# A change to a kernel

A Trainium2 kernel in Tile. Each change is traced through the code before it is run; then its result is given, and at the end why.

## The inputs

From the reference program:

~~~python
D_MODEL = 1024
BATCH = 1
SEQ = 2048
DEPTH = 1
CHUNK = 64
BAND_PREV = 8
BAND = (BAND_PREV + 1) * CHUNK
REL_CLIP = 256
N_REL = REL_CLIP + CHUNK
W_A = D_MODEL // 2
HEAD_A = 64
H_A = W_A // HEAD_A
W_B = D_MODEL // 2
HEAD_B = 64
H_B = W_B // HEAD_B
DECAY_LORA = 64
A_LORA = 64
GATE_LORA = 128
D_FF = 4 * D_MODEL
ATT_COLS = 3 * W_A
RWKV_COLS = 3 * W_B + DECAY_LORA + A_LORA + GATE_LORA
GATE_COLS = 2 * D_MODEL
IN_COLS = ATT_COLS + RWKV_COLS + GATE_COLS
RMS_EPS = 1e-6
GN_EPS = HEAD_B * 1e-5
NEG_INF = -1e30
kernel_name = "chunked_attn_rwkv7_gated_hybrid"
_drawn_inputs = setup_inputs
def setup_inputs(seed: int = 0) -> dict:
    key = jax.random.key(seed)
    ks = jax.random.split(key, 24)
    L = DEPTH
    def nrm(k, shape, scale):
        return jax.random.normal(k, shape, jnp.float32) * scale
    return {
        "x": nrm(ks[0], (BATCH, SEQ, D_MODEL), 1.0),
        "pre_mix_g": 1.0 + nrm(ks[1], (L, D_MODEL), 0.05),
        "w_in": nrm(ks[2], (L, D_MODEL, IN_COLS), D_MODEL ** -0.5),
        "gate_bias": nrm(ks[3], (L, GATE_COLS), 0.1),
        "rel_bias": nrm(ks[4], (L, H_A, N_REL), 0.5),
        "shift_mu": jax.random.uniform(ks[5], (L, RWKV_COLS), jnp.float32),
        "w0": jax.random.uniform(ks[6], (L, W_B), jnp.float32, -5.0, 0.5),
        "w2": nrm(ks[7], (L, DECAY_LORA, W_B), 0.1),
        "a0": nrm(ks[8], (L, W_B), 0.1),
        "a2": nrm(ks[9], (L, A_LORA, W_B), A_LORA ** -0.5),
        "g2": nrm(ks[10], (L, GATE_LORA, W_B), GATE_LORA ** -0.5),
        "k_k": 0.85 + nrm(ks[11], (L, W_B), 0.05),
        "k_a": 1.0 + nrm(ks[12], (L, W_B), 0.05),
        "r_k": nrm(ks[13], (L, H_B, HEAD_B), 0.1),
        "ln_x_w": 1.0 + nrm(ks[14], (L, W_B), 0.05),
        "ln_x_b": nrm(ks[15], (L, W_B), 0.05),
        "proj_a": nrm(ks[16], (L, W_A, D_MODEL), W_A ** -0.5),
        "proj_b": nrm(ks[17], (L, W_B, D_MODEL), W_B ** -0.5),
        "w_out": nrm(ks[18], (L, D_MODEL, D_MODEL), D_MODEL ** -0.5),
        "post_mix_g": 1.0 + nrm(ks[19], (L, D_MODEL), 0.05),
        "pre_ffn_g": 1.0 + nrm(ks[20], (L, D_MODEL), 0.05),
        "w_up": nrm(ks[21], (L, D_MODEL, D_FF), D_MODEL ** -0.5),
        "w_down": nrm(ks[22], (L, D_FF, D_MODEL), D_FF ** -0.5),
        "post_ffn_g": 1.0 + nrm(ks[23], (L, D_MODEL), 0.05),
    }
def setup_inputs(seed=0):
    import zlib
    import numpy as np
    out = dict(_drawn_inputs(seed))
    spreads = {}
    factors = {}
    for name, (base, spread) in spreads.items():
        noise = np.random.default_rng([zlib.crc32(name.encode()), seed]).standard_normal(out[name].shape)
        drawn = base * np.exp(spread * noise) if base else spread * noise
        out[name] = __import__('jax').numpy.asarray(drawn.astype(out[name].dtype))
    for name, factor in factors.items():
        out[name] = (out[name] * factor).astype(out[name].dtype)
    return out
~~~

## The kernel

This version passes the check below. Parts that the changes do not touch are left out, as marked.

~~~python
import math
from contextlib import ExitStack
from itertools import chain
import concourse.bass as bass
import concourse.tile as tile
from concourse import mybir
from concourse.masks import make_identity
F32 = mybir.dt.float32
BF16 = mybir.dt.bfloat16
F32R = mybir.dt.float32r
AF = mybir.ActivationFunctionType
ALU = mybir.AluOpType
AX = mybir.AxisListType
PSUM = bass.MemoryType.PSUM
DRAM = bass.MemoryType.DRAM
P = 128
D = 1024
KB = D // P
FF = 4096
HW = 512
NP = 4
G = 512
GT = G // P
C = 64
# ... lines 25 to 51 left out
    "bk30": 474,
    "bo3": 474,
    "x0": 440,
    "z0": 48, "a0": 48, "ss0": 110, "v0": 110, "bk00": 131, "bk01": 131, "bo0": 131, "at0": 131, "A00": 146, "A01": 146,
    "z1": 146, "a1": 146, "ss1": 227, "v1": 227, "w0": 227, "bk10": 240, "bk11": 240, "bo1": 246, "at1": 240,
    "A10": 258, "A11": 258, "z2": 290, "a2": 290, "w1": 290,
    "ss2": 350, "v2": 350, "bk20": 384, "bk21": 384, "bo2": 390, "at2": 545, "A20": 396, "A21": 396,
    "z3": 404, "a3": 404, "w2": 545, "t10": 440, "ss3": 456, "v3": 474, "t20": 456, "ug0": 470, "ug1": 470,
    "at3": 600, "w3": 600,
    "yt10": 600, "yt11": 600, "t11": 626, "t21": 639, "ug2": 652, "ug3": 652,
}
BANKS = {
    **{f"bk{p}{h}": "r" for p in range(2) for h in range(2)}, "A01": "r", "A11": "r",
# ... lines 65 to 70 stand in the diff
GATE0 = 1536 + 1792
def advance(steps, n=None):
    while n is None or n > 0:
        if next(steps, steps) is steps:
            return
        n = n and n - 1
class Block:
    def __init__(self, tc, a, out):
        self.tc, self.nc, self.a, self.out = tc, tc.nc, a, out
        self.S = a["x"].shape[0]
        self.NG = self.S // G
    def load_raw(self, src, k, n):
        raw = self.wp.tile([P, k, n], F32, tag="raw", name="wraw")
        self.nc.sync.dma_start(raw, src)
        return raw
    def wsplit(self, src, tag, k, n, bufs=2, lower=None):
# ... lines 87 to 89 left out
        hi = w.tile([P, k, n], F32R, tag=tag + "h", bufs=bufs, name="whi")
        lo = w.tile([P, k, n], F32R, tag=tag + "l", bufs=bufs, name="wlo")
        self.split(hi, lo, raw, lower)
        return hi, lo
    def split(self, hi, lo, src, lower=None):
        high = self.high = self.nc.scalar.copy(hi, src)
        lower = lower or self.nc.vector
        self.low = lower.tensor_tensor(lo, src, hi.bitcast(F32), ALU.subtract).ins
        return high.ins
    def mm3(self, ps, terms, by_part=False):
        nc = self.nc
        n, last, mm = 0, 3 * len(terms) - 1, []
        pairs = [((lh, rh), (lh, rl), (ll, rh)) for lh, ll, rh, rl in terms]
        for l, r in chain(*(zip(*pairs) if by_part else pairs)):
            mm.append(nc.tensor.matmul(ps, l, r, start=n == 0, stop=n == last).ins)
            n += 1
        return mm
    def queue_behind(self, ins, first):
        info = mybir.DependencyInfo(mybir.DependencyClass.NoSync, mybir.DependencyReason.DATA)
        self.tc.add_manual_dep(ins, first.name, info, reason="order of TensorE's queue")
    def place(self, mm, n):
        self.places.append((mm.ins, n))
# ... lines 112 to 114 left out
    def bank_of(self, name):
        pool, tag = {"a": (self.pa, "a"), "r": (self.pr, "wus"), "y": (self.py, "y")}[BANKS.get(name, "a")]
        return lambda shape, label: pool.tile(shape, F32, tag=tag, name=label)
    def placed(self):
        for ins, n in self.places:
            self.queue_behind(ins, self.dl[n])
    def w_in(self, col):
        return self.a["w_in"][col // P].rearrange("p (k n) -> p k n", k=KB)
    def follow(self):
        for ins, done in zip((self.high.ins, self.low), self.emptied[-3] if len(self.emptied) > 2 else ()):
            if done is not None:
                self.queue_behind(ins, done.ins)
    def dense(self, col):
        first = bool(self.raws)
        wh, wl = self.wsplit(self.w_in(col), "w", KB, P, lower=self.nc.gpsimd if first else None)
        if first:
            n = 1 - len(self.raws)
            self.queue_behind(self.high.ins, self.highs[n])
        self.follow()
        ps = self.pd.tile([P, G], F32, tag="d", name="psd")
        terms = [(wh[:, k], wl[:, k], self.h[0][:, k], self.h[1][:, k]) for k in range(KB)]
        if first:
            pairs = [(u, h) for u, _, h, _ in terms] + [(v, h) for _, v, h, _ in terms] + [(u, l) for u, _, _, l in terms]
            self.mm = [
                self.nc.tensor.matmul(ps, l, r, start=n == 0, stop=n == len(pairs) - 1).ins
                for n, (l, r) in enumerate(pairs)
            ]
            self.queue_behind(self.mm[0], self.last_idle)
            if self.idle is not None:
                for i in range(BETWEEN):
                    self.queue_behind(self.mm[i + 1], self.idle(1, self.mm[i]))
                self.idle = None
        else:
            self.mm = self.mm3(ps, terms, True)
        self.dl += self.mm
        return ps
    def rstd(self, pool, ssq, scale, eps, post=None):
        nc = self.nc
        v = pool.tile([P, 1], F32, tag="rs_v", bufs=4, name="rs_v")
        v_ins = nc.gpsimd.tensor_scalar(v, ssq, scale, eps, ALU.mult, ALU.add)
        r = pool.tile([P, 1], F32, tag="rs_r", bufs=4, name="rs_r")
        r_ins = nc.gpsimd.tensor_tensor(r, v, self.nhalf[:, 0:1], ALU.pow)
        self.roots = v_ins.ins, r_ins.ins
        if post is not None:
            r2 = pool.tile([P, 1], F32, tag="rs_p", bufs=4, name="rs_p")
            nc.gpsimd.tensor_scalar(r2, r, post, None, ALU.mult)
            r = r2
        return r
    def gain(self, pool, src, name, bufs=1):
        t = pool.tile([P, D], F32, tag="gain", bufs=bufs, name=name)
        self.gained = self.nc.sync.dma_start(t, src[None, :].to_broadcast((P, D))).ins
        return t
    def constants(self, ctx, mixing):
        tc, nc, a = self.tc, self.nc, self.a
        keep = ctx.enter_context(tc.tile_pool(name="const", bufs=1))
        cp = mixing.enter_context(tc.tile_pool(name="mconst", bufs=1, side="right"))
        dp = ctx.enter_context(tc.tile_pool(name="scratch", bufs=1, space=DRAM))
        nrow = sum(n for _, n in ROWS)
        self.cst = cp.tile([P, nrow], F32, name="cst")
        nc.sync.dma_start(self.cst, a["cst"])
        off, at = {}, 0
# ... lines 176 to 179 left out
        self.ident = keep.tile([P, P], F32, name="ident")
        make_identity(nc, self.ident)
# ... lines 182 to 195 left out
        for h in range(2):
            nc.vector.tensor_copy(self.id64[h * C : h * C + C], self.ident[h * C : h * C + C, h * C : h * C + C])
        self.cmat = cp.tile([P, P], F32, name="cmat")
        nc.vector.scalar_tensor_tensor(
            self.cmat, self.bones.bitcast(F32), -1.0 / C, self.ident, op0=ALU.mult, op1=ALU.add
        )
        self.masks = cp.tile([P, 2, C], F32, name="masks")
        for t, op in ((self.masks[:, 1], ALU.is_gt), (self.masks[:, 0], ALU.is_ge)):
            nc.vector.memset(t, 1.0)
            for h in range(2):
                sl = t[h * C : h * C + C]
                nc.gpsimd.affine_select(
                    sl, sl, [[1, C]], op, 0.0, base=0, channel_multiplier=-1
# ... lines 209 to 214 left out
        self.st = [cp.tile([P, C], F32, name=f"st{p}") for p in range(NP)]
        for t in self.st:
# ... lines 217 to 220 left out
        with tc.tile_pool(name="setup", bufs=1, side="right") as sp:
            eye = sp.tile([2, 32, 16], F32, name="eye")
            nc.vector.memset(eye, 1.0)
            nc.gpsimd.affine_select(
                eye, eye, [[1, 32], [-2, 16]], ALU.is_equal, 0.0, base=0, channel_multiplier=-1
# ... lines 226 to 228 left out
            for x in ("w2", "a2"):
                raw2.append(sp.tile([P, HW], F32, name="raw2"+x))
                for h in range(2):
                    nc.sync.dma_start(raw2[-1][h * C : h * C + C], a[x])
            behind = lambda x: self.queue_behind(x.ins, self.last_low)
            for par in range(2):
                r = slice(par * C, par * C + C)
                nc.scalar.copy(self.wh[par], raw2[par])
                o = slice(C - par * C, P - par * C)
                nc.vector.memset(self.wl[par][o].bitcast(F32), 0.0)
                behind(nc.vector.tensor_tensor(
                    self.wl[par][r], raw2[par][r], self.wh[par][r].bitcast(F32), ALU.subtract
# ... lines 241 to 249 left out
        def derived(name, src, n, s1, s2=None):
            t = cp.tile([P, n], F32, name=name)
            if s2 is None:
                nc.vector.tensor_scalar(t, src, s1, None, ALU.mult)
            else:
                nc.vector.tensor_scalar(t, src, s1, s2, ALU.mult, ALU.add)
# ... lines 256 to 286 left out
    def alloc_h(self):
        hi = self.hp.tile([P, KB, G], F32R, tag="hh", name="hh")
        lo = self.hp.tile([P, KB, G], F32R, tag="hl", name="hl")
        return hi, lo
    def first_norm(self, sp, pt):
# ... lines 292 to 294 left out
        for t in range(GT):
            xs.append(sp.tile([P, D], F32, tag="x", bufs=GT, name="x"))
# ... lines 297 to 303 left out
        last = None
        def turn(n, behind=None):
            nonlocal last
            for i in range(n):
# ... lines 308 to 314 left out
                last = mm
# ... lines 316 to 324 left out
        first = self.scaled
# ... lines 326 to 332 left out
    def next_norm(self, g, sp, pt):
        pin, dma = self.tc.keep_in_program_order, self.nc.sync.dma_start
        xs = []
        def load(t):
            xs.append(sp.tile([P, D], F32, tag="x", bufs=2, name="x"))
# ... lines 338 to 359 left out
    def bank(self, pt):
# ... lines 361 to 381 left out
    def lower(self, ks, behind=None):
        hi, lo = self.h
# ... lines 384 to 391 left out
        ps = self.dense(RW0 + blk * P)
# ... lines 393 to 396 left out
        self.emptied.append((nc.scalar.activation(out, ps, AF.Copy, scale=self.omu[:, blk : blk + 1]), None))
# ... lines 398 to 402 left out
    def lora_wa(self, g):
        nc, lp = self.nc, self.lp
        rows = [slice(0, C), slice(C, P)]
# ... lines 406 to 408 left out
        self.lo = []
        for par in range(2):
# ... lines 411 to 416 left out
        ps = self.bank_of("za"[par] + str(p))([P, G], ("ps_z", "ps_a")[par])
        pc = slice(p * P, (p + 1) * P)
        mm = self.nc.tensor.matmul(ps, self.wh[par][:, pc], self.lo[par], start=True, stop=False)
# ... lines 420 to 430 left out
        nc.scalar.activation(lg, lg, AF.Tanh, scale=0.5)
# ... lines 432 to 434 left out
    def rwkv_pre(self, g, p, rp, NA, out, between):
        nc = self.nc
        pc = slice(p * P, (p + 1) * P)
        col = slice(p, p + 1)
# ... lines 439 to 466 left out
        nc.scalar.activation(Ei, cum, AF.Exp, scale=-1.0)
# ... lines 468 to 473 left out
        nc.scalar.activation(sq, k, AF.Square, scale=self.kk[:, col])
        pss = self.bank_of(f"ss{p}")([P, GT, 2], "ps_ss")
# ... lines 476 to 485 left out
        for par in range(2):
# ... lines 487 to 496 left out
        nc.scalar.activation(tk, ta, AF.Identity, scale=self.hka[:, col], bias=self.c1[:, col])
# ... lines 498 to 502 left out
        for par in range(2):
            rw = slice(par * C, par * C + C)
# ... lines 505 to 541 left out
        for h in range(2):
            cs = slice(h * 4, h * 4 + 4)
            pst = self.bank_of(f"bk{p}{h}")([P, 4, 2, C], "ps_bk")
# ... lines 545 to 559 left out
        for h in range(2):
            bank = self.bank_of(f"A{p}{h}")
            both = [bank([P, 4, P], "ps_A") for _ in range(2)]
            for j in range(4):
                c = h * 4 + j
                for par, psA in enumerate(both):
                    rw = slice(par * C, par * C + C)
# ... lines 567 to 579 left out
        for par in range(2):
# ... lines 581 to 614 left out
        for par in range(2):
# ... lines 616 to 618 left out
        for par in range(2):
            nc.gpsimd.tensor_copy(XT[par * C : par * C + 32, :, :, 0:32], XD[par * C : par * C + 32])
        self.X1, self.XT, self.Z = X1, XT, XZ[:, 1]
    def rwkv_blocks(self, Rs, b):
        nc, X1, XT = self.nc, self.X1, self.XT
        first, second = [], []
        Z = self.Z
        parts = [(slice(r, r + 32), slice(r + 32, r + C)) for r in (0, C)]
        ps = self.pa.tile([P, 2, NC, 32], F32, tag="a", name="ps_t1")
# ... lines 628 to 633 left out
        for lo, hi in parts:
            nc.scalar.copy(Z[hi], ps[hi])
        ps = self.pa.tile([P, 2, NC, 32], F32, tag="a", name="ps_t2")
# ... lines 637 to 643 left out
        for lo, hi in parts:
# ... lines 645 to 647 left out
    def rwkv_turn(self, p, AR):
        nc = self.nc
        rows = [slice(0, C), slice(C, P)]
        WA = self.xp.tile([P, NC, 2, C], F32, tag="WA", name="WA")
        ps = self.bank_of(f"at{p}")([P, 4, P], "ps_at")
# ... lines 653 to 656 left out
        for par in range(2):
# ... lines 658 to 660 left out
    def rwkv_values(self, p, R):
        nc = self.nc
        SV, BR, WA = (R[x] for x in ("SV", "BR", "WA"))
        rows = [slice(0, C), slice(C, P)]
        ps = self.bank_of(f"w{p}")([P, NC, C], "ps_w")
        for c in range(NC):
            for par in range(2):
                ow = rows[1 - par]
# ... lines 669 to 672 left out
    def rwkv_trans(self, b, Rs):
        nc, xp = self.nc, self.xp
        rows = [slice(0, C), slice(C, P)]
        halves = [slice(0, 4), slice(4, 8)]
        banks = ((self.pa, "a"), (self.pr, "wus"))
        for q, R in enumerate(Rs):
            XT, WA, SV = (R[x] for x in ("XT", "WA", "SV"))
            GT = R["GT"] = xp.tile([P, NC, C], F32, tag="GT", name="GT")
# ... lines 681 to 693 left out
        for q, R in enumerate(Rs):
            AR, SV, GT, BR = (R[x] for x in ("AR", "SV", "GT", "BR"))
            pool, tag = banks[q]
            TQ = R["TQ"] = xp.tile([P, NC, 2, C], F32, tag="TQ", name="TQ")
            for h, cs in enumerate(halves):
                ps = pool.tile([P, 4, 2, C], F32, tag=tag, name="ps_tq")
                for j in range(4):
                    c = h * 4 + j
                    for par in range(2):
                        nc.tensor.matmul(
                            ps[rows[par], j], GT[rows[par], c], BR[rows[par], c, par, 0:2], start=True, stop=True
                        )
                nc.vector.tensor_tensor(
                    TQ[:, cs, 0], ps[:, :, 0], self.id64[:, None, :].to_broadcast((P, 4, C)), ALU.add
                )
                nc.vector.tensor_tensor(TQ[:, cs, 1], ps[:, :, 1], AR[:, 0, cs], ALU.add)
            Y = R["Y"] = self.py.tile([P, NC, C], F32, tag="y", name="ps_y")
            for c in range(NC):
                for par in range(2):
                    nc.tensor.matmul(Y[rows[par], c], BR[:, c, par, 1], SV[:, c, par], start=c == 0, stop=False)
            S0 = R["S0"] = xp.tile([P, NC, C], F32, tag="GT", name="S0")
            ps = self.pa.tile([P, NC, C], F32, tag="a", name="ps_s0")
            for c in range(NC):
                for par in range(2):
                    nc.tensor.matmul(ps[rows[par], c], BR[:, c, par, 0], SV[:, c, par], start=True, stop=True)
            nc.vector.tensor_tensor(S0, ps, R["gC"][:, :, None].to_broadcast((P, NC, C)), ALU.mult)
            R["ST"] = xp.tile([P, NC - 1, C], F32, tag="ST", name="ST")
            yield
    def rwkv_chunk(self, p, c, R):
        nc = self.nc
        TQ, ST, Y = (R[x] for x in ("TQ", "ST", "Y"))
        S = self.st[p] if c == 0 else ST[:, c - 1]
        ps = self.pr.tile([P, C], F32, tag="wus", name="ps_st")
        rows = [slice(0, C), slice(C, P)]
        for r in rows:
            mm = nc.tensor.matmul(ps[r], TQ[r, c, 0], S[r], start=True, stop=True)
            if r.start == 0:
                self.pin(mm, f"st{p}{c}")
        for r in rows:
            nc.tensor.matmul(Y[r, c], TQ[r, c, 1], S[r], start=False, stop=c == NC - 1)
        nc.vector.scalar_tensor_tensor(
            ST[:, c] if c < NC - 1 else self.st[p], ps, R["gC"][:, c : c + 1], R["S0"][:, c],
            op0=ALU.mult, op1=ALU.add,
        )
    def rwkv_post(self, p, R):
        nc = self.nc
        pc = slice(p * P, (p + 1) * P)
        col = slice(p, p + 1)
# ... lines 742 to 745 left out
        nc.vector.tensor_reduce(var, yq, AX.X, ALU.add)
        nc.gpsimd.tensor_scalar(var, var, 1.0 / C, GN_EPS, ALU.mult, ALU.add)
# ... lines 748 to 750 left out
        nc.vector.tensor_tensor(yn, Y, rs[:, :, None].to_broadcast((P, NC, C)), ALU.mult)
# ... lines 752 to 756 left out
        for h in range(2):
            ps = self.pr.tile([C, 4, P], F32, tag="wus", name="ps_yt")
            for j in range(4):
                mm = nc.tensor.transpose(ps[:, j], yn[:, h * 4 + j], self.ident)
                if j == 0:
                    self.pin(mm, f"yt{p}{h}")
            cs = slice(h * 4, h * 4 + 4)
            nc.scalar.activation(
                yf3[0:C, cs], ps[:, :, 0:C], AF.Identity, scale=self.gw[0:C, col], bias=self.gb[0:C, col]
            )
            nc.scalar.activation(
                yf3[C:P, cs], ps[:, :, C:P], AF.Identity, scale=self.gwo[:, col], bias=self.gbo[:, col]
            )
        self.tc.keep_in_program_order(nc.vector.tensor_tensor(yf, yf, bv, ALU.add))
        ps = self.py.tile([P, G], F32, tag="y", name="ps_g")
        mm = self.mm3(ps, [(*(x[:, pc] for x in self.g2), *self.lg)])
        if f"g{p}" in PINS:
            self.places.append((mm[0], PINS[f"g{p}"]))
        nc.vector.tensor_tensor(yf, yf, ps, ALU.mult)
        nc.gpsimd.dma_start(self.yd[p], yf)
    def gate(self, i):
        nc = self.nc
        ps = self.dense(GATE0 + i * P)
        t = self.sp.tile([P, G], F32, tag="gate", bufs=2, name="gate")
        self.emptied.append((nc.scalar.activation(t, ps, AF.Tanh, scale=0.5, bias=self.hgb[:, i : i + 1]), None))
        nc.scalar.dma_start(self.gd[i], t)
    def phase_rwkv(self, g, quads):
        tc = self.tc
        with ExitStack() as ctx:
            def pool(name, bufs, **kw):
                return ctx.enter_context(tc.tile_pool(name=name, bufs=bufs, reuse_waits="tile", **kw))
            rp = pool("rw", 3)
# ... lines 789 to 793 left out
            self.pa = pool("rwpa", 2, space=PSUM)
            self.pr = pool("rwpr", 2, space=PSUM)
            self.py = pool("rwpy", 2, space=PSUM)
# ... lines 797 to 855 left out
            def load(b):
                sums.append(next(quads)(b))
                advance(sums[-1], 1)
            for i in range(3):
# ... lines 860 to 864 left out
                elif i == 1:
# ... lines 866 to 872 left out
            load([self.tmp("cmb") for _ in range(4)])
            ops = chain(*sums)
            for i in range(19):
                advance(rec, 1)
                if i == 1:
                    load([self.tmp("cmb") for _ in range(4)])
# ... lines 879 to 887 left out
            gate()
            advance(sums[-1], 2)
            post = [self.rwkv_post(2 + q, nxt[q]) for q in range(2)]
            for p in post:
                advance(p, 1)
            gate(LAST)
            for p in post:
                advance(p)
            gate(2 * KB)
            self.placed()
    def recurrence(self, b, Rs):
        for c in range(NC):
            for q in range(2):
                self.rwkv_chunk(2 * b + q, c, Rs[q])
            yield
    def att_pair(self, g, p, beside):
        nc, ap = self.nc, self.ap
        rows = [slice(0, C), slice(C, P)]
        first, lastg = g == 0, g == self.NG - 1
        KK = ap.tile([P, 2, 2, G], F32R, tag="KK", name="KK")
        VV = ap.tile([P, 2, GT, 2, 2, C], F32R, tag="VV", name="VV")
        if not first:
# ... lines 910 to 931 stand in the diff
        copied = nc.scalar.copy(vf, ps)
        self.emptied.append((copied, None))
        self.copied = copied.ins
        pst = self.pt.tile([P, GT, P], F32, tag="t", name="ps_vt")
        for t in range(GT):
            nc.tensor.transpose(pst[:, t], vf[:, t * P : (t + 1) * P], self.ident)
        pv4 = pst.rearrange("p t (e d) -> p t e d", d=C)
        for t in range(GT):
            nc.scalar.copy(VV[:, 1, t, :, 0], pv4[:, t])
            nc.vector.tensor_tensor(VV[:, 1, t, :, 1], pv4[:, t], VV[:, 1, t, :, 0].bitcast(F32), ALU.subtract)
        if not lastg:
            nc.gpsimd.dma_start(self.kc[p], KK[:, :, 1].bitcast(F32))
            nc.gpsimd.dma_start(self.vc[p], VV[:, 1].bitcast(F32))
        self.finish(p - 1)
        advance(beside, 1)
# ... lines 947 to 1008 stand in the diff
            return
        nc, ap = self.nc, self.ap
        ya, sm = self.unscaled.pop(p)
# ... lines 1012 to 1018 stand in the diff
        nc.vector.tensor_tensor(ya, ya, ps, ALU.mult)
        self.split(self.ya[0][:, p], self.ya[1][:, p], ya)
        self.low_of_last = self.low
    def build_bias(self, sp, dp, behind):
        nc = self.nc
        self.skew = dp.tile([8, P * 769], F32, name="skew")
        band = self.band = dp.tile([8, 768], F32, name="band")
        ext = sp.tile([8, 768], F32, name="ext")
        nc.sync.dma_start(ext[:, 383:703], self.a["rel_rev"])
        nc.gpsimd.memset(ext[:, 703:768], 0.0)
        behind(nc.vector.tensor_scalar(ext[:, 383:703], ext[:, 383:703], -1.0, None, ALU.mult))
        nc.vector.tensor_copy(ext[:, 0:383], ext[:, 383:384].to_broadcast((8, 383)))
# ... lines 1031 to 1045 left out
    def load_bias(self, h):
        nc = self.nc
        t = self.ap.tile([P, 640], F32, tag="bias", name="bias")
        rows = self.skew[h][0 : P * 768].rearrange("(q m) -> q m", m=768)
        nc.sync.dma_start(t, rows[:, 127 : 127 + 640])
        return t
    def bias_corners(self):
        far = self.tmp("far", (P, C))
        self.nc.gpsimd.memset(far, -NEG)
        rows = self.skew[:, 0 : P * 768].rearrange("h (q m) -> q h m", m=768)
        for q, c in ((slice(0, C), 127 + 576), (slice(C, P), 127)):
            self.nc.sync.dma_start(rows[q, :, c : c + C], far[q, None, :].to_broadcast((C, 8, C)))
    def phase_attention(self, g):
        tc, nc = self.tc, self.nc
        self.yctx = ExitStack()
        yp = self.yctx.enter_context(tc.tile_pool(name="ya", bufs=1, side="right", reuse_waits="tile"))
        self.ya = self.alloc_y(yp)
        yp.tile([P, 120], F32, tag="pad", bufs=1, name="pad")
        self.bp = self.yctx.enter_context(tc.tile_pool(name="br", bufs=2, side="right", reuse_waits="tile"))
        with ExitStack() as ctx:
            e = ctx.enter_context
            self.ap = e(tc.tile_pool(name="at", bufs=2, reuse_waits="tile"))
# ... lines 1068 to 1086 stand in the diff
            self.ap.tile([P, 80], F32, tag="pad", bufs=1, name="pad")
            y = self.load_y()
            self.finish(NP - 1)
            for i in range(KB):
                nc.gpsimd.dma_start(self.md[i], self.branch(y, 1, i))
    def alloc_y(self, yp):
        return [yp.tile([P, NP, G], F32R, tag="y" + x, bufs=1, name="y" + x) for x in "hl"]
    def load_y(self):
        nc, ap = self.nc, self.ap
        hi, lo = [ap.tile([P, NP, G], F32R, tag=t, name="y" + x) for t, x in (("KK", "h"), ("VV", "l"))]
        for p in range(NP):
            y = ap.tile([P, G], F32, tag=("y", "vf")[p % 2], bufs=1, name="yraw")
            nc.sync.dma_start(y, self.yd[p])
            self.split(hi[:, p], lo[:, p], y)
        return hi, lo
    def branch(self, y, br, i):
# ... lines 1103 to 1110 left out
        ps = self.pd.tile([P, G], F32, tag="d", name="ps_p")
        self.mm3(ps, [(wh[:, k], wl[:, k], y[0][:, k], y[1][:, k]) for k in range(NP)])
        self.emptied.append((None, nc.vector.scalar_tensor_tensor(t, t, 1.0, ps, op0=ALU.add, op1=ALU.mult)))
        return t
    def phase_merge(self, g, o, op, between, beside):
        tc, nc, a = self.tc, self.nc, self.a
        with ExitStack() as ctx:
            e = ctx.enter_context
            cp = e(tc.tile_pool(name="mgc", bufs=1, reuse_waits="tile"))
            po = e(tc.tile_pool(name="mgpo", bufs=4, space=PSUM, reuse_waits="tile"))
# ... lines 1121 to 1123 left out
            for i in range(KB):
                mb = self.bp.tile([P, G], F32, tag="mb", bufs=3, name="mb")
                nc.sync.dma_start(mb, self.md[i])
                t = self.branch(self.ya, 0, i)
                nc.vector.tensor_tensor(t, t, mb, ALU.add)
                self.merged = self.split(mh[:, i], ml[:, i], t)
            self.yctx.close()
            for n in range(2):
                ps = [po.tile([P, 512], F32, tag="o", name="ps_o") for _ in range(GT)]
                for k in range(KB):
# ... lines 1134 to 1136 left out
                    for t in range(GT):
                        ts = slice(t * P, (t + 1) * P)
                        for j, (l, r) in enumerate(((mh, wh), (mh, wl), (ml, wh))):
# ... lines 1140 to 1146 left out
                ns = slice(n * 512, (n + 1) * 512)
                for t in range(GT):
                    sq = op.tile([P, 512], F32, tag="sqo", bufs=2, name="sqo")
                    squares = nc.scalar.activation(sq, ps[t], AF.Square, accum_out=self.ssq[:, g, t, n : n + 1])
                    scaled = nc.vector.tensor_tensor(o[t][:, ns], ps[t], gp[:, ns], ALU.mult)
                if n == 0:
                    self.banks = squares.ins, scaled.ins
            advance(between)
    def residual(self, g, mp, bank):
        nc = self.nc
        for t in range(GT):
            ts = slice(t * P, (t + 1) * P)
# ... lines 1159 to 1163 left out
            nc.gpsimd.tensor_tensor(s[:, 0:1], s[:, 0:1], s[:, 1:2], ALU.add)
            r = self.rstd(mp, s[:, 0:1], 0.25 / D, RMS_EPS, post=0.5)
            nc.vector.scalar_tensor_tensor(x, o, r, x, op0=ALU.mult, op1=ALU.add)
            nc.gpsimd.dma_start(self.x1[g][ts], x)
            ssq = mp.tile([P, 1], F32, tag="ssqo", bufs=4, name="ssq2")
            nc.scalar.activation(o, x, AF.Square, accum_out=ssq)
            r = self.rstd(mp, ssq, 1.0 / D, RMS_EPS)
            self.queue_behind(nc.scalar.activation(o, x, AF.Copy, scale=r).ins, self.copied)
            yield
            for h in range(2):
                ps = bank()
                for j in range(4):
                    k = h * 4 + j
                    nc.tensor.transpose(ps[:, j], o[:, k * P : (k + 1) * P], self.ident)
                f = mp.tile([P, 4, P], F32, tag="hf", bufs=2, name="hf")
                g2 = self.g2c[:, h * 4 : h * 4 + 4, None].to_broadcast((P, 4, P))
                nc.vector.tensor_tensor(f, ps, g2, ALU.mult)
                nc.gpsimd.dma_start(self.ht[g][:, h * 4 : h * 4 + 4, ts], f)
            yield
    def combine(self, b, load, store):
# ... lines 1184 to 1187 left out
        for n, (o, x, y) in enumerate(((0, 1, 0), (1, 3, 1), (3, 3, 0), (2, 2, 3))):
            self.tc.keep_in_program_order(nc.vector.tensor_tensor(b[o], b[x], b[y], ALU.subtract))
# ... lines 1190 to 1194 left out
    def combinations(self, half):
        dma = self.nc.gpsimd.dma_start
        KH = KB // 2
        g0, g1 = (self.ht[2 * half + i] for i in range(2))
        for k in range(KH):
            src = (g0[:, k], g1[:, k], g0[:, KH + k], g1[:, KH + k])
            yield lambda b, get=dma, src=src, k=k: self.combine(
                b, lambda i, t: get(t, src[i]), lambda i, t: dma(self.td[half][:, i, k], t)
            )
    def down_combinations(self):
        dma = self.nc.gpsimd.dma_start
        rows = self.a["w_down"].rearrange("(i j p) (h n) -> i j h p n", j=2, p=P, h=2)
        for i in range(FF // P // 2):
            yield lambda b, get=dma, i=i: self.combine(
                b, lambda c, t: get(t, rows[i, c // 2, c % 2]), lambda c, t: dma(self.wd[c][i // 2][:, i % 2], t)
            )
    def load_in_order(self, dst, src):
        self.tc.keep_in_program_order(self.nc.sync.dma_start(dst, src))
# ... lines 1213 to 1215 left out
    def split_here(self, hi, lo):
        high = self.nc.scalar.copy(hi, lo.bitcast(F32))
        self.nc.vector.tensor_tensor(lo, lo.bitcast(F32), hi.bitcast(F32), ALU.subtract)
        return high.ins
    def first_half(self, g, bp):
        bh, bl = self.b1 = [bp.tile([P, KB, G], F32R, tag="b" + x, name="b" + x) for x in "hl"]
        for k in range(0, KB, 2):
            ks = slice(k, k + 2)
            self.nc.sync.dma_start(bl[:, ks].bitcast(F32), self.ht[g][:, ks])
            high = self.split_here(bh[:, ks], bl[:, ks])
            self.queue_behind(high, self.second if g else self.merged)
            yield
    def phase_up(self, half, zp, rp, cb, pn, early):
        tc, nc, a = self.tc, self.nc, self.a
        KH = KB // 2
        lo4, hi4 = slice(0, KH), slice(KH, KB)
        with ExitStack() as ctx:
            e = ctx.enter_context
            tb = e(tc.tile_pool(name="ht", bufs=1, reuse_waits="tile"))
            up = e(tc.tile_pool(name="up", bufs=1, reuse_waits="tile"))
            late = e(tc.tile_pool(name="ops2", bufs=1, side="right", reuse_waits="tile"))
            sp = e(tc.tile_pool(name="ops", bufs=1, side="right", reuse_waits="tile"))
# ... lines 1238 to 1242 left out
            T = {
                n: [tb.tile([P, KH, G], F32R, name=n + x) for x in "hl"] for n in ("t4", "b22", "t1", "t3", "t2")
            }
            def operands():
                td, g1 = self.td[half], self.ht[2 * half + 1]
                for n, src in (
                    ("t2", td[:, 3]), ("t3", td[:, 1]), ("t1", td[:, 0]), ("b22", g1[:, hi4]), ("t4", td[:, 2])
                ):
                    h, l = T[n]
                    for k in (0, 2):
                        ks = slice(k, k + 2)
                        nc.sync.dma_start(l[:, ks].bitcast(F32), src[:, ks])
                        self.queue_behind(self.split_here(h[:, ks], l[:, ks]), copied)
# ... lines 1256 to 1264 left out
            def parts(src, tag, n):
                pool = sp if tag in ("a1", "s12") else late
                hl = [pool.tile([P, n, P], F32R, tag=tag + x, name=tag + x) for x in "hl"]
                self.cast = self.split(*hl, src)
                return [[x[:, i : i + KH] for x in hl] for i in range(0, n, KH)]
            def hidden(dst, src, x):
                nc.vector.tensor_tensor(dst, src, x, ALU.add)
                self.relu = nc.scalar.activation(dst, dst, AF.Relu).ins
                nc.scalar.activation(dst, dst, AF.Square)
            def keep(q, i, src):
                nc.gpsimd.dma_start(self.xd[q][i // 2][:, i % 2], src)
            def first(i, src):
# ... lines 1277 to 1280 left out
            def sums(i, x):
                for o, l, r, op in ((3, X[:, 2], X[:, 1], ALU.add), (4, X[:, 3], x, ALU.subtract),
# ... lines 1283 to 1296 left out
            last = None
            for i in range(FF // P // 2):
# ... lines 1299 to 1337 left out
                last = i, x
            sums(*last)
    def phase_down(self, half, zp, rp, cb, pn, beside_of):
# ... lines 1341 to 1343 left out
        with ExitStack() as ctx:
            e = ctx.enter_context
            cp = e(tc.tile_pool(name="ffu", bufs=1, reuse_waits="tile"))
            op = e(tc.tile_pool(name="ffo", bufs=2, side="right", reuse_waits="tile"))
            bp = e(tc.tile_pool(name="ffb", bufs=2, side="right", reuse_waits="tile"))
            ring = e(tc.tile_pool(name="ring", bufs=2, side="right", reuse_waits="tile"))
            pt = e(tc.tile_pool(name="ffp", bufs=2, space=PSUM, reuse_waits="tile"))
# ... lines 1351 to 1355 left out
            c0, c1 = slice(0, G), slice(G, D)
# ... lines 1357 to 1381 left out
            def bank():
# ... lines 1383 to 1406 left out
            def final(t):
# ... lines 1408 to 1412 left out
                rows = slice(g * G + ts.start, g * G + ts.stop)
# ... lines 1414 to 1424 left out
                for n in (1, 0):
                    ns = slice(n * G, (n + 1) * G)
                    scaled = nc.vector.scalar_tensor_tensor(
# ... lines 1428 to 1470 left out
    def run(self):
        tc, e = self.tc, None
        with ExitStack() as ctx, ExitStack() as mixing:
# ... lines 1474 to 1479 left out
            self.hp = e(tc.tile_pool(name="h", bufs=1))
            with tc.tile_pool(name="p0", bufs=2, reuse_waits="tile") as sp, \
                 tc.tile_pool(name="p0p", bufs=4, space=PSUM, reuse_waits="tile") as pt:
# ... lines 1483 to 1485 left out
            for g in range(self.NG):
                self.phase_rwkv(g, sums)
                self.phase_attention(g)
                with ExitStack() as c:
                    cmb = c.enter_context(tc.tile_pool(name="p1", bufs=1, reuse_waits="tile"))
                    if g + 1 == self.NG:
                        cmb.tile([P, 4 * G], F32, tag="pad", name="pad")
                    sp = c.enter_context(tc.tile_pool(name="p0", bufs=2, reuse_waits="tile"))
                    if g + 1 < self.NG:
                        sp.tile([P, 32], F32, tag="pad", bufs=1, name="pad")
                    pt = c.enter_context(tc.tile_pool(name="p0p", bufs=2, space=PSUM, reuse_waits="tile"))
                    op = c.enter_context(tc.tile_pool(name="mo", bufs=1, reuse_waits="tile"))
                    if g + 1 == self.NG:
                        cmb = c.enter_context(tc.tile_pool(name="p2", bufs=1, reuse_waits="tile"))
# ... lines 1500 to 1507 left out
            zp = e(tc.tile_pool(name="z", bufs=2, reuse_waits="tile"))
            bp = e(tc.tile_pool(name="b", bufs=1, reuse_waits="tile"))
            rp = e(tc.tile_pool(name="raw", bufs=4, side="right", reuse_waits="tile"))
            cb = e(tc.tile_pool(name="cb", bufs=3, side="right", reuse_waits="tile"))
            pn = e(tc.tile_pool(name="ffpd", bufs=4, space=PSUM, reuse_waits="tile"))
# ... lines 1513 to 1533 left out
ROWS = [
# ... lines 1535 to 1537 left out
def layout(inputs):
# ... lines 1539 to 1548 left out
    rows = [np.asarray(inputs[name])[0].reshape(n, P) for name, n in ROWS]
# ... lines 1550 to 1566 left out
~~~

## The check

Each version is built for the chip and then run in the instruction-level simulator with its race detector on. The run must end, and the outputs must be finite and agree with the reference within bounds. A version can fail by a data race, a semaphore race, a deadlock, NaN or inf, wrong values, a read of memory that it has not written, or a refusal by the build. The simulator fills memory that was never written with NaN and refuses most reads of bytes that still belong to an earlier tile. Tile gives a tile its slot at its first write; tiles of one tag take their slots in the order in which the code first writes them, while other ready work may be reordered; a deadlock over slots is found when the kernel is built.

## Change 1, to the kernel above

~~~diff
--- before.py
+++ after.py
@@ -65,6 +65,11 @@
     "at0": "y", "z1": "y", "a1": "y", "w0": "y", "at1": "y", "w1": "y",
     "bk20": "r", "bk21": "r", "at2": "a", "w2": "a", "A21": "r", "at3": "a", "w3": "a", "bo1": "y", "bo2": "y", "z3": "y", "a3": "y",
 }
+ORDERS = (
+    ("0a", "1a") * 3,
+    ("0a", "1b", "1b", "0a", "1b", "0a", "1a", "0b", "1a", "0b", "1a", "0b"),
+)
+SCB, PTB = 4, 4
 DEC = math.exp(-0.5)
 ATT0 = 0
 RW0 = 1536
@@ -910,22 +915,15 @@
             nc.sync.dma_start(KK[:, :, 0].bitcast(F32), self.kc[p])
             nc.sync.dma_start(VV[:, 0].bitcast(F32), self.vc[p])
         ps = self.dense(ATT0 + p * P)
-        QA = ap.tile([P, 2, G], F32R, tag="QA", name="QA")
-        QB = ap.tile([P, 2, G], F32R, tag="QB", name="QB")
-        for par in range(2):
-            rw, ow = rows[par], rows[1 - par]
-            nc.scalar.activation(QA[rw, par], ps[rw], AF.Copy, scale=-0.125)
-            act = nc.scalar.activation(QB[ow, par], ps[rw], AF.Copy, scale=-0.125)
-            for dst in (QB[rw, par], QA[ow, par]):
-                dve = nc.vector.scalar_tensor_tensor(
-                    dst, ps[rw], -0.125, QA[rw, par].bitcast(F32), op0=ALU.mult, op1=ALU.subtract
-                )
+        QQ = ap.tile([P, 2, G], F32R, tag="QQ", name="QQ")
+        act = nc.scalar.activation(QQ[:, 0], ps, AF.Copy, scale=-0.125)
+        dve = nc.vector.scalar_tensor_tensor(
+            QQ[:, 1], ps, -0.125, QQ[:, 0].bitcast(F32), op0=ALU.mult, op1=ALU.subtract
+        )
         self.emptied.append((act, dve))
         ps = self.dense(ATT0 + HW + p * P)
-        for par in range(2):
-            rw, ow = rows[par], rows[1 - par]
-            act = nc.scalar.copy(KK[rw, par, 1], ps[rw])
-            dve = nc.vector.tensor_tensor(KK[ow, par, 1], ps[rw], KK[rw, par, 1].bitcast(F32), ALU.subtract)
+        act = nc.scalar.copy(KK[:, 0, 1], ps)
+        dve = nc.vector.tensor_tensor(KK[:, 1, 1], ps, KK[:, 0, 1].bitcast(F32), ALU.subtract)
         self.emptied.append((act, dve))
         ps = self.dense(ATT0 + 2 * HW + p * P)
         vf = ap.tile([P, G], F32, tag="vf", bufs=1, name="vf")
@@ -947,62 +945,71 @@
         ya = ap.tile([P, G], F32, tag="ya", name="ya")
         sm = ap.tile([P, 2 * GT], F32, tag="sm", name="sm")
         self.unscaled[p] = ya, sm
-        for par in range(2):
-            pv = self.pv.tile([P, 2, 2 * P], F32, tag="pv", name="ps_pv")
-            bias = self.load_bias(2 * p + par)
-            Kv = KK[:, par].rearrange("p h n -> p (h n)")
-            for half in range(2):
-                PTh, PTl = self.pts[self.npt % 2]
-                self.npt += 1
-                for b in range(2):
-                    qb = half * 2 + b
-                    k0 = qb * P if not first else G
-                    n = (qb + 5) * P - k0
-                    s0 = 640 - n
-                    h1 = (n // 2) if n > 512 else n
-                    pss = self.psc.tile([P, 1024], F32, tag="s", name="ps_s")
-                    c0 = 512 - h1 if n > 512 else 0
-                    qs = slice(qb * P, (qb + 1) * P)
-                    for lo_, w in ((0, h1), (h1, n - h1)):
-                        if not w:
-                            continue
-                        for i, q in enumerate((QA, QB)):
-                            nc.tensor.matmul(
-                                pss[:, c0 + lo_ : c0 + lo_ + w], q[:, par, qs],
-                                Kv[:, k0 + lo_ : k0 + lo_ + w], start=i == 0, stop=i == 1,
-                            )
-                    sc = ap.tile([P, 640], F32, tag="sc", name="sc")
-                    mn = ap.tile([P, 1], F32, tag="mn", bufs=4, name="mn")
-                    least = nc.vector.tensor_tensor_reduce(
-                        sc[:, 0:n], bias[:, s0:640], pss[:, c0 : c0 + n], 1.0, 3.0e38,
-                        ALU.add, ALU.min, mn,
+        bias = [self.load_bias(2 * p + h) for h in range(2)]
+        Kv = [KK[:, x].rearrange("p h n -> p (h n)") for x in range(2)]
+        apart = mybir.DependencyInfo(mybir.DependencyClass.Sync, mybir.DependencyReason.DATA)
+        for qb in range(GT):
+            k0 = qb * P if not first else G
+            n = (qb + 5) * P - k0
+            s0, nk = 640 - n, n // P
+            qs = slice(qb * P, (qb + 1) * P)
+            pss = self.psc.tile([P, 1536], F32, tag="s", name="ps_s")
+            base = (0, 1024) if n <= 512 else (128, 768)
+            cuts = {"a": (slice(0, n),) * 2} if n <= 512 else {
+                "a": (slice(0, 384), slice(n - 384, n)), "b": (slice(384, n), slice(0, n - 384)),
+            }
+            done = {}
+            for x in ORDERS[n > 512]:
+                h, cut = int(x[0]), x[1]
+                i = done[x] = done.get(x, -1) + 1
+                w = cuts[cut][h]
+                mm = nc.tensor.matmul(
+                    pss[:, base[h] + w.start : base[h] + w.stop], QQ[rows[h], i == 1, qs],
+                    Kv[i == 2][rows[h], k0 + w.start : k0 + w.stop], start=i == 0, stop=i == 2,
+                ).ins
+                if x == "1b":
+                    shared = mm
+                elif x == "0b" and i == 0:
+                    self.tc.add_manual_dep(mm, shared.name, apart, reason="both heads write this bank")
+            if qb % 2 == 0:
+                pv = self.pv.tile([P, 2, 2 * P], F32, tag="pv", name="ps_pv")
+            parts = []
+            for h in range(2):
+                sc = ap.tile([P, 640], F32, tag="sc", bufs=SCB, name="sc")
+                mn = ap.tile([P, 1], F32, tag="mn", bufs=4, name="mn")
+                least = nc.vector.tensor_tensor_reduce(
+                    sc[:, 0:n], bias[h][:, s0:640], pss[:, base[h] : base[h] + n], 1.0, 3.0e38,
+                    ALU.add, ALU.min, mn,
+                )
+                if p and qb + h == 0:
+                    self.queue_behind(self.low_of_last, least.ins)
+                col = h * GT + qb
+                nc.scalar.activation(
+                    sc[:, 0:n], sc[:, 0:n], AF.Exp, scale=-1.0, bias=mn, accum_out=sm[:, col : col + 1]
+                )
+                pst = self.pt.tile([P, 5, P], F32, tag="t", name="ps_pt")
+                for j in range(nk):
+                    nc.tensor.transpose(pst[:, j], sc[:, j * P : (j + 1) * P], self.ident)
+                hi, lo = (ap.tile([P, 5, P], F32R, tag="P" + x, bufs=PTB, name="PT" + x) for x in "hl")
+                nc.scalar.copy(hi[:, 0:nk], pst[:, 0:nk])
+                nc.vector.tensor_tensor(lo[:, 0:nk], pst[:, 0:nk], hi[:, 0:nk].bitcast(F32), ALU.subtract)
+                parts.append((hi, lo))
+            for h in range(2):
+                terms = [(x, j) for x in parts[h] for j in range(nk)]
+                for i, (x, j) in enumerate(terms):
+                    kb = k0 // P + j
+                    st = VV[:, kb // GT, kb % GT, h].rearrange("p s d -> p (s d)")
+                    nc.tensor.matmul(
+                        pv[:, h, qb % 2 * P : (qb % 2 + 1) * P], st, x[:, j], start=i == 0, stop=i == len(terms) - 1
                     )
-                    if p and par + qb == 0:
-                        self.queue_behind(self.low_of_last, least.ins)
-                    col = par * GT + qb
-                    nc.scalar.activation(
-                        sc[:, 0:n], sc[:, 0:n], AF.Exp, scale=-1.0, bias=mn, accum_out=sm[:, col : col + 1]
+            if qb % 2:
+                y2 = ap.tile([C, 2, 2 * P], F32, tag="y2", bufs=1, name="y2")
+                nc.scalar.copy(y2, pv[C:P])
+                for h in range(2):
+                    nc.vector.tensor_tensor(
+                        ya[rows[h], (qb - 1) * P : (qb + 1) * P], pv[0:C, h], y2[:, h], ALU.add
                     )
-                    nk = n // P
-                    pst = self.pt.tile([P, 5, P], F32, tag="t", name="ps_pt")
-                    for j in range(nk):
-                        nc.tensor.transpose(pst[:, j], sc[:, j * P : (j + 1) * P], self.ident)
-                    kt0 = b + 5 - nk
-                    hv = PTh[:, kt0 : kt0 + nk, b * P : (b + 1) * P]
-                    lv = PTl[:, kt0 : kt0 + nk, b * P : (b + 1) * P]
-                    nc.scalar.copy(hv, pst[:, 0:nk])
-                    nc.vector.tensor_tensor(lv, pst[:, 0:nk], hv.bitcast(F32), ALU.subtract)
-                kts = [kt for kt in (5, 0, 1, 2, 3, 4) if not first or half * 2 + kt >= GT]
-                terms = [(x, kt) for x in (PTh, PTl) for kt in kts]
-                for i, (x, kt) in enumerate(terms):
-                    kb = half * 2 + kt
-                    st = VV[:, kb // GT, kb % GT, par].rearrange("p s d -> p (s d)")
-                    nc.tensor.matmul(pv[:, half], st, x[:, kt], start=i == 0, stop=i == len(terms) - 1)
-            pvf = pv.rearrange("p h q -> p (h q)")
-            y2 = ap.tile([C, G], F32, tag="y2", bufs=1, name="y2")
-            nc.scalar.copy(y2, pvf[C:P])
-            nc.vector.tensor_tensor(ya[rows[par]], pvf[0:C], y2, ALU.add)
-            if par == 0:
+            if qb == 1:
                 advance(beside, 1)
     def finish(self, p):
         if p < 0:
@@ -1012,7 +1019,7 @@
         nc.vector.reciprocal(sm, sm)
         each = ap.tile([P, GT, 2, C], F32, tag="each", bufs=1, name="each")
         nc.scalar.copy(each, sm.rearrange("p (e q) -> p q e", q=GT)[:, :, :, None].to_broadcast((P, GT, 2, C)))
-        ps = self.pv.tile([P, GT, P], F32, tag="pv", name="ps_rb")
+        ps = self.pt.tile([P, GT, P], F32, tag="t", name="ps_rb")
         for qb in range(GT):
             nc.tensor.transpose(ps[:, qb], each[:, qb].rearrange("p e d -> p (e d)"), self.ident)
         ps = ps.rearrange("p q n -> p (q n)")
@@ -1068,19 +1075,12 @@
             pp = e(tc.tile_pool(name="atp", bufs=1, reuse_waits="tile"))
             self.psc = e(tc.tile_pool(name="atps", bufs=1, space=PSUM, reuse_waits="tile"))
             self.pt = e(tc.tile_pool(name="atpt", bufs=1, space=PSUM, reuse_waits="tile"))
-            self.pv = e(tc.tile_pool(name="atpv", bufs=2, space=PSUM, reuse_waits="tile"))
-            self.pts, self.npt = [], 0
-            for i in range(2):
-                t = [pp.tile([P, 6, 2 * P], F32R, name=f"PT{x}{i}") for x in "hl"]
-                for y in t:
-                    nc.gpsimd.memset(y[:, 0, P : 2 * P].bitcast(F32), 0.0)
-                    nc.gpsimd.memset(y[:, 5, 0:P].bitcast(F32), 0.0)
-                self.pts.append(t)
+            self.pv = e(tc.tile_pool(name="atpv", bufs=1, space=PSUM, reuse_waits="tile"))
             self.unscaled = {}
             beside = iter(())
             if g:
                 beside = self.residual(
-                    g - 1, pp, lambda: self.pv.tile([P, 4, P], F32, tag="pv", name="ps_ht")
+                    g - 1, pp, lambda: self.pt.tile([P, 4, P], F32, tag="t", name="ps_ht")
                 )
             for p in range(NP):
                 self.att_pair(g, p, beside)
~~~

### Trace

1. The diff, in order.
- Constants: `ORDERS`, `SCB`, `PTB`.
- Q: `QA`/`QB` become one `QQ` [P,2,G], index 0 high, 1 low. `KK` index 1 changes from head to high/low.
- Scores: loop by `qb` with both heads at once. `pss` grows from 1024 to 1536 columns, and matmuls contract 64 rows, with a manual Sync edge.
- Softmax and transposes: `sc` bufs 4; `Ph`/`Pl` tiles bufs 4 replace the persistent `PTh`/`PTl`.
- Values: one `pv` per two query blocks; `y2` [C,2,256]; `ya` written in halves.
- `advance(beside, 1)` moves to `qb == 1`.
- `ps_rb` and `ps_ht` move from `pv` to `pt`, tag "t". `pv` bufs goes from 2 to 1. The memsets of PT go.

2. PSUM space. `pss` is 1536·4 = 6144 B = 3 banks; tag "t" is 640·4 = 2560 B, padded to 2 banks; `pv` is 512·4 = 1 bank. Total 6. Before: 2 + 2 + 2·1 = 6. The other PSUM pools are unaltered, so the total holds. SBUF: QA+QB 16 KiB become 8; PT 24 KiB become 2·4·2560 = 20 KiB; `sc` grows by 5 KiB. The net shrinks by 7 KiB. `bias` holds two tiles of a tag in a bufs=2 pool, both live for a pair; the next pair's loads wait for their release.

3. Bank crossing. For n = 640, `base = (128, 768)`: 0a covers 128..512 (bank 0), 0b 512..768 (bank 1), 1b 768..1024 (bank 1), 1a 1024..1408 (bank 2). No matmul crosses a bank. For group 0, k0 = 512 and n = 128, 256, 384, 512; head 0 is in 0..n (bank 0), head 1 in 1024..1024+n (bank 2). Every column read by `least` is written.

4. Do two row tiles write one bank at once? Head 0 contracts partitions 0..63 and head 1 64..127, so these are different row tiles. The Trainium skill's PSUM page says such writes into one bank × quadrant collide, and that queue order alone does not prevent it. Only bank 1 has both. The n = 640 order puts 1b at positions 1, 2, 4 and 0b at 7, 9, 11. `shared` is overwritten by each 1b, so at position 7 it is the third, last 1b. `add_manual_dep(mm, shared.name, apart)` carries class Sync, unlike the NoSync of `queue_behind`, so the first 0b waits for that 1b's completion. Matmuls complete in program order, so the first two 1b are done as well. The second and third 0b stand behind the first by accumulating on the same columns. In the other direction, the next block's 1b needs the `pss` slot, released only after both `least` reads, which waited for 0b. The collision question closes there.

5. Do start flags clear an open group? 0b's start clears bits of bank 1, 1b's columns included, but 1b is complete, and clearing does not touch data. In bank 0 and bank 2 there is one group each. With n ≤ 512 the heads are two banks apart. Counts: `done` gives i = 0, 1, 2 for each key, three occurrences per key in both orders; each group gets one start and one stop.

6. Products. i = 0: QQ high × K high; i = 1: QQ low × K high; i = 2: QQ high × K low. The low·low product is dropped, of order the square of the float32r rounding. `Kv[i == 2]` indexes a Python list; `QQ[rows[h], i == 1, qs]` indexes with a bool, which is an int 0/1 in Python. The operands' partitions agree, `rows[h]` on both.

7. K cache. Loads go to `KK[:, :, 0]`, stores come from `KK[:, :, 1]`, [P,2,G] on both sides; the middle index now means high/low at the writer and the reader alike. In group 0 the half 0 is unwritten; k0 = G keeps reads at 512 and above. The V index gives kb = 4 + j there, so kb//GT = 1. For a later group, qb = 3: k0 = 384, kb = 3..7, inside VV's 8 blocks.

8. Are unwritten parts of `hi`/`lo` read? The copies write 0:nk, and the terms use j < nk. With nk = 1 only block 0 is used. The zero padding that the memsets supplied is thus no longer read. `sc[:, 0:n]` is written by the reduce, then transposed in nk blocks; `pst` block 4 starts at 2048 B, its own bank.

9. `pv`. Four groups share its bank (h × qb parity). Can interleaved starts wipe a partial? They are emitted one after another in TensorE's stream, all with full 128-row contraction; same-bank TensorE writes in one tile get queue order. Group h = 0 has its stop before h = 1 starts, and nothing is accumulated into it later. Evacuation at qb 1 and 3: `pv[C:P]` to `y2`, then `pv[0:C, h]` + `y2[:, h]` into `ya` columns 0..256 and 256..512. One PSUM input each, and both heads are written before `finish` multiplies. The bank tracker orders ScalarE's and VectorE's reads against TensorE.

10. Slots with bufs=1. Could tag "t" deadlock? Order: `ps_vt(p)`, `ps_rb(p-1)`, then `ps_pt` for qb 0, 1, two `ps_ht`, then `ps_pt` for qb 2, 3. `ps_vt` is freed by its copies; `ps_rb` by `nc.vector.tensor_tensor(ya, ya, ps, ALU.mult)`, whose `ya` was finished from `pv` in the preceding pair. `low_of_last` is queued behind the first `least` of pair p, but it does not read `ps_rb`. That `least` needs `pss`, bias and an `sc` slot, none held by `low_of_last`; `ya` has two slots and pair p takes the other one. No cycle. In `residual` each `ps_ht` is consumed before the next and before the `yield`, so none is held over a yield. Its `o` stems from the earlier advance, behind the `copied` that precedes it.

11. Advances: one before the loop and one at qb == 1, 2·4 = 8, as `residual` yields 2·4 = 8 times. `pv` with one slot: qb 2's first write waits for the reads at qb 1, which depend on nothing later. `sc` 4, `mn` 4 and P tiles 4 take two per block and are freed in order.

12. Empty pool: at g = 0 `pp` now gets no tile. The Trainium skill does not say how that builds; nothing in print refuses it.

13. Engine legality: `QQ[:, 1]` takes PSUM and SBUF inputs from partition 0; the K split likewise. The sums column `h * GT + qb` matches "(e q)" in `finish`. `emptied` still gets one pair per dense block.

14. Weighing. The riskiest new access is bank 1 written by both row tiles; the Sync edge from the last 1b to the first 0b, with slot release on the way back, closes it. What remains is builder behaviour: the bool index, the empty pool, and whether the same-engine Sync edge becomes a wait. The forecast is a pass.

Verdict before the run: it passes the check (chance of passing: 79 in 100).

### Result

The version failed with a data race.

~~~text
PsumBankConflict: PSUM bank conflict (core 0): PE WRITE(ps_s_8147) and the earlier PE WRITE(ps_s_8147) both use PSUM bank 3, partitions 0-31, and nothing orders them: the earlier instruction is PE instruction #4184 and engine PE is only synchronized with PE instructions through #4179. PSUM collision: two Tensor Engine matmuls from different row tiles (stationary operands at SBUF partitions 64 and 0, tiling mode 64x128) write the same PSUM bank quadrant (partitions 0-127 and 0-127) without ordering. The PE array runs different row tiles of one tiling mode concurrently; on trn2 this is NRT error 1004 (PSUM_COLLISION) at 4 or more fp32 columns per matmul and silently wrong sums at 1-2 columns.
Prior Instruction I-8152 :  PE Matmult out=[dt.float32@ps_s_8147_set+768:[[1536, 128], [1, 256]]] in=[dt.float32r@KK_8002_set+132096:[[2048, 64], [1, 256]], dt.float32r@QQ_8037_set+65536:[[1024, 64], [1, 128]]] start_tensor_calc=False stop_tensor_calc=True tile_size=(64, 128) tile_position=(64, 0) 
Current Instruction I-8155 :  PE Matmult out=[dt.float32@ps_s_8147_set+512:[[1536, 128], [1, 256]]] in=[dt.float32r@KK_8002_set+384:[[2048, 64], [1, 256]], dt.float32r@QQ_8037_set:[[1024, 64], [1, 128]]] start_tensor_calc=True stop_tensor_calc=False tile_size=(64, 128) tile_position=(0, 0) 
~~~

## Trying a fix

Both writes are TensorE matmuls into PSUM bank 3, the middle bank of `pss`. I-8152 writes columns 768..1024 from row tile 64 with stop set: the third "1b". I-8155 writes 512..768 from row tile 0 with start set: the first "0b". `ORDERS[1]` leaves one "0a" and one "1a" between them. The new Sync edge names the right pair, yet TensorE is synchronized only through #4179, short of #4184, so the edge between two instructions of one engine gave no wait. The change put both heads into this bank. The repair here supplies a completion wait through another engine: a ScalarE read of a finished "1b" column, with the first "0b" behind that read. Separate banks would need four for `pss`, likely more than is free. This is the only printed score bank that both heads write.

~~~diff
--- before.py
+++ after.py
@@ -968,6 +968,8 @@
                     Kv[i == 2][rows[h], k0 + w.start : k0 + w.stop], start=i == 0, stop=i == 2,
                 ).ins
-                if x == "1b":
-                    shared = mm
+                if x == "1b" and i == 2:
+                    seen = ap.tile([P, 1], F32, tag="seen", name="seen")
+                    c1 = base[1] + w.start
+                    shared = nc.scalar.copy(seen, pss[:, c1 : c1 + 1]).ins
                 elif x == "0b" and i == 0:
                     self.tc.add_manual_dep(mm, shared.name, apart, reason="both heads write this bank")
~~~

ScalarE's read of column 768 waits for the third "1b", and the first "0b" waits for ScalarE, by the manual Sync edge and by same-bank tracking between two engines. That should raise TensorE's synchronized count past the last "1b". The `seen` tiles need two small SBUF slots, well inside the 7 KiB saved, and no PSUM. Remaining risks are the never-read `seen` and a later fault that this stop hid. Chance of passing: 77 in 100.

The patched version passed the check.

The run confirms that ordering the first "0b" behind ScalarE's read of a finished "1b" column cures the race; the patched version was not run on a chip. It does not show whether the manual edge or the same-bank tracking supplies the wait, as both were present. Given up is "0b" starting without waiting for ScalarE. Head 1's `least` could replace the unused `seen` only if all three "1a" and that `least` were moved ahead of the first "0b", since it also reads the "1a" columns and is emitted after every "0b" in the printed code; that order was not run.

## Why change 1 failed

The deciding rule is in the Trainium skill's PSUM page: different row tiles must not write one bank at the same time, and software has to keep them apart. Tile gives two TensorE accesses to one bank queue order only. Before the change every score matmul contracted all 128 partitions of `QA` or `QB`, so one row tile wrote `pss`.

A chip's fate is unclear (not run). The skill gives error 1004 for colliding writes this wide, yet `0b` follows a `0a` of its own row tile issued after the last `1b`, which may separate them in time.

The trace in hindsight. Step 4 went wrong. It found the right bank, the right pair and the right rule, then closed on "the first 0b waits for that 1b's completion". That took the class name Sync as proof of a semaphore wait, and nothing printed shows a wait between two instructions of one engine. The patched version keeps the shared bank and the manual edge, but starts that edge from a ScalarE read.

Step 5's "1b is complete" inherits the error: without a wait, `0b`'s start could clear the bank's bits while the last `1b` is still adding, if the two overlap. Step 14 listed the edge among unknown builder behaviour but still named it as the closing line. The positions 1, 2, 4 and 7, 9, 11, and the net fall of 7 KiB in SBUF, recount correctly.

To carry over. When a change lets matmuls from different row tiles, here with stationary operands at partitions 0 and 64, write one PSUM bank, do not accept a manual dependency between two TensorE instructions as synchronization unless an actual wait can be shown; check whether each row tile has its own bank or a completion wait, such as one through another engine, stands between their writes.
